# A change to a kernel

A Trainium2 kernel in Tile. Each change is traced through the code before it is run; then its result is given, and at the end why.

## The inputs

From the reference program:

~~~python
D_MODEL = 2048
BATCH = 1
SEQ = 256
DEPTH = 1
N_META = 16
GDN_HEADS = 16
GDN_DK = 128
GDN_DV = 128
CONV_K = 4
CHUNK = 64
FOX_HEADS = 16
FOX_DH = 128
Q_BLOCK = 128
D_FF = 4 * D_MODEL
NORM_EPS = 1e-6
GDN_QK = GDN_HEADS * GDN_DK
GDN_V = GDN_HEADS * GDN_DV
GDN_CONV_DIM = 2 * GDN_QK + GDN_V
FOX_W = FOX_HEADS * FOX_DH
IN_SPLITS = (GDN_CONV_DIM, GDN_V, GDN_HEADS, GDN_HEADS, 3 * FOX_W, FOX_HEADS, D_MODEL, D_MODEL)
N_IN = sum(IN_SPLITS)
IN_SPLIT_IDX = tuple(int(i) for i in np.cumsum(IN_SPLITS)[:-1])
kernel_name = "gdn_fox_gated_hybrid_block"
_drawn_inputs = setup_inputs
def setup_inputs(seed: int = 0) -> dict:
    key = jax.random.key(seed)
    ks = jax.random.split(key, 20)
    f32 = jnp.float32
    nrm = lambda k, shape, scale: jax.random.normal(k, shape, f32) * scale
    gain = lambda k, shape: 1.0 + 0.02 * jax.random.normal(k, shape, f32)
    x = nrm(ks[0], (BATCH, SEQ, D_MODEL), 1.0)
    meta_tokens = nrm(ks[1], (N_META, D_MODEL), 1.0)
    mix_norm_g = gain(ks[2], (DEPTH, D_MODEL))
    w_in = nrm(ks[3], (DEPTH, D_MODEL, N_IN), D_MODEL ** -0.5)
    conv_w = nrm(ks[4], (DEPTH, CONV_K, GDN_CONV_DIM), CONV_K ** -0.5)
    a_log = jnp.log(jax.random.uniform(ks[5], (DEPTH, GDN_HEADS), f32, 1.0, 16.0))
    dt = jnp.exp(jax.random.uniform(ks[6], (DEPTH, GDN_HEADS), f32, math.log(1e-3), math.log(1e-1)))
    dt_bias = dt + jnp.log(-jnp.expm1(-dt))
    gdn_norm_g = gain(ks[7], (DEPTH, GDN_DV))
    w_o_gdn = nrm(ks[8], (DEPTH, GDN_V, D_MODEL), GDN_V ** -0.5)
    fox_q_norm_g = gain(ks[9], (DEPTH, FOX_DH))
    fox_k_norm_g = gain(ks[10], (DEPTH, FOX_DH))
    fox_f_bias = jax.random.uniform(ks[11], (DEPTH, FOX_HEADS), f32, 3.0, 6.0)
    w_o_fox = nrm(ks[12], (DEPTH, FOX_W, D_MODEL), FOX_W ** -0.5)
    w_out = nrm(ks[13], (DEPTH, D_MODEL, D_MODEL), D_MODEL ** -0.5)
    mlp_norm_g = gain(ks[14], (DEPTH, D_MODEL))
    w_up = nrm(ks[15], (DEPTH, D_MODEL, D_FF), D_MODEL ** -0.5)
    w_down = nrm(ks[16], (DEPTH, D_FF, D_MODEL), D_FF ** -0.5)
    final_norm_g = gain(ks[17], (D_MODEL,))
    return {"x": x, "meta_tokens": meta_tokens, "mix_norm_g": mix_norm_g, "w_in": w_in,
            "conv_w": conv_w, "a_log": a_log, "dt_bias": dt_bias, "gdn_norm_g": gdn_norm_g,
            "w_o_gdn": w_o_gdn, "fox_q_norm_g": fox_q_norm_g, "fox_k_norm_g": fox_k_norm_g,
            "fox_f_bias": fox_f_bias, "w_o_fox": w_o_fox, "w_out": w_out, "mlp_norm_g": mlp_norm_g,
            "w_up": w_up, "w_down": w_down, "final_norm_g": final_norm_g}
def setup_inputs(seed=0):
    import zlib
    import numpy as np
    out = dict(_drawn_inputs(seed))
    spreads = {}
    factors = {'mix_norm_g': 4.657,
     'gdn_norm_g': 8.0,
     'fox_q_norm_g': 8.0,
     'fox_k_norm_g': 8.0,
     'mlp_norm_g': 12.695,
     'final_norm_g': 7.906}
    for name, (base, spread) in spreads.items():
        noise = np.random.default_rng([zlib.crc32(name.encode()), seed]).standard_normal(out[name].shape)
        drawn = base * np.exp(spread * noise) if base else spread * noise
        out[name] = __import__('jax').numpy.asarray(drawn.astype(out[name].dtype))
    for name, factor in factors.items():
        out[name] = (out[name] * factor).astype(out[name].dtype)
    return out
~~~

## The kernel

This version passes the check below. Parts that the changes do not touch are left out, as marked.

~~~python
from contextlib import ExitStack
import concourse.bass as bass
import concourse.tile as tile
from concourse import mybir
from concourse.masks import make_identity
from concourse._compat import with_exitstack
F32 = mybir.dt.float32
F32R = mybir.dt.float32r
BF16 = mybir.dt.bfloat16
AF = mybir.ActivationFunctionType
ALU = mybir.AluOpType
AX = mybir.AxisListType
P = 128
D = 2048
KT = D // P
NM = 16
T = NM + 256
H = 16
DFF = 4 * D
EPS = 1e-6
NEG = -1e30
LAST = 8
TMP_BUFS = {"t128": 10, "t272": 10, "t512": 4}
C_Q, C_K, C_V, C_Z = 0, 2048, 4096, 6144
C_B, C_FQ, C_FK, C_FV, C_F = 8192, 8224, 10272, 12320, 14368
C_GA, C_GB = 14384, 16432
@with_exitstack
def hybrid_block(ctx: ExitStack, tc: tile.TileContext, x, meta_tokens, mix_norm_g, w_in, conv_w, a_log,
# ... lines 29 to 31 left out
    xf = x.rearrange("b s d -> (b s) d")
    outf = out.rearrange("b s d -> (b s) d")
    win = w_in.rearrange("l k n -> (l k) n")
    wog = w_o_gdn.rearrange("l k n -> (l k) n")
    wof = w_o_fox.rearrange("l k n -> (l k) n")
# ... lines 37 to 39 left out
    const = ctx.enter_context(tc.tile_pool(name="const", bufs=1))
    big = ctx.enter_context(tc.tile_pool(name="big", bufs=6))
    heads = ctx.enter_context(tc.tile_pool(name="heads", bufs=16))
    tmp = ctx.enter_context(tc.tile_pool(name="tmp", bufs=1, reuse_waits="tile"))
    wraw = ctx.enter_context(tc.tile_pool(name="wraw", bufs=3))
    wspl = ctx.enter_context(tc.tile_pool(name="wspl", bufs=3))
    dram = ctx.enter_context(tc.tile_pool(name="dram", bufs=1, space=bass.MemoryType.DRAM))
    psA = ctx.enter_context(tc.tile_pool(name="psA", bufs=4, space=bass.MemoryType.PSUM))
    psS = ctx.enter_context(tc.tile_pool(name="psS", bufs=4, space=bass.MemoryType.PSUM))
    def tt(shape, name, dtype=F32):
        n = 1
        for d in shape[1:]:
            n *= d
        for size, tag in ((128, "t128"), (272, "t272"), (512, "t512")):
            if n <= size:
                return tmp.tile(shape, dtype, name=name, tag=tag, bufs=TMP_BUFS[tag])
        raise ValueError(n)
    def big_tile(shape, name, dtype=F32):
        return big.tile(shape, dtype, name=name, tag="big")
    def head_tile(name, dtype=F32):
        return heads.tile([P, 256], dtype, name=name, tag="head")
    def ps_tile():
        return psS.tile([P, 512], F32, name="ps", tag="ps")
    def acc_tile():
        return psA.tile([P, 512], F32, name="acc", tag="acc")
    act, dve, pe, pool = nc.scalar, nc.vector, nc.tensor, nc.gpsimd
    def acopy(out, in_, scale=1.0):
        act.activation(out=out, in_=in_, func=AF.Copy, scale=scale)
    def f(ap):
        return ap.bitcast(F32)
    tasks = []
    done = set()
    def pump():
        for g in list(tasks):
            try:
                next(g)
            except StopIteration:
                tasks.remove(g)
    def drain():
        while tasks:
            pump()
    def until(*names):
        while not all(n in done for n in names):
            yield
    def pause(n):
        for _ in range(n):
            yield
    def split(raw, nk, ncol):
        wh = wspl.tile([P, nk, ncol], F32R, name="wh", tag="wh")
        wl = wspl.tile([P, nk, ncol], F32R, name="wl", tag="wl")
        with tc.high_priority():
            acopy(wh, raw)
            dve.tensor_tensor(out=wl, in0=raw, in1=f(wh), op=ALU.subtract)
        return wh, wl
    ahead = []
    def load(wv, c0, ncol, k, per):
        raw = wraw.tile([P, per, ncol], F32, name="raw", tag="raw")
        nc.sync.dma_start(out=raw, in_=wv[:, k:k + per, c0:c0 + ncol])
        return raw
    def stream(w, c0, ncol, nkt, k0=0):
        per = 2048 // ncol
        wv = w.rearrange("(kt p) n -> p kt n", p=P)
        for a in range(0, nkt, per):
            half = per // 2
            cuts = (0, half, per)
            if ahead:
                raw = ahead.pop(0)
                if len(ahead):
                    cuts = (0, 2, 4, per)
            else:
                raw = load(wv, c0, ncol, k0 + a, per)
            for b, e in zip(cuts, cuts[1:]):
                wh, wl = split(raw[:, b:e, :], e - b, ncol)
                for i in range(e - b):
                    yield a + b + i, wh[:, i, :], wl[:, i, :]
    def part(m, kt, i, n0, n1):
        return m[kt // 8][:, kt % 8, i, n0:n1]
    def gemm_ws(w, c0, m, n0, n1):
        n = n1 - n0
        accs = [acc_tile(), acc_tile()]
        for kt, wh, wl in stream(w, c0, 256, KT):
            for c in range(2):
                s = slice(c * P, (c + 1) * P)
                o = accs[c][:, 0:n]
                if n <= 256:
                    pe.matmul(accs[c][:, 0:2 * n].rearrange("p (a n) -> p a n", a=2), wh[:, s],
                              m[kt // 8][:, kt % 8, :, n0:n1], start=(kt == 0), stop=False)
                else:
                    pe.matmul(o, wh[:, s], part(m, kt, 0, n0, n1), start=(kt == 0), stop=False)
                    pe.matmul(o, wh[:, s], part(m, kt, 1, n0, n1), start=False, stop=False)
                pe.matmul(o, wl[:, s], part(m, kt, 0, n0, n1), start=False, stop=(kt == KT - 1))
            pump()
        return accs
    def sum_parts(dst, acc):
        acopy(dst, acc[:, 256:512])
        dve.tensor_tensor(out=dst, in0=acc[:, 0:256], in1=dst, op=ALU.add)
    def gemm_ts(w, c0, lh, ll, nkt, k0=0, last=0, finish=None):
        accs = [acc_tile(), acc_tile()]
        def step(kt, wh, wl, t):
            a, b = lh(kt, t), ll(kt, t)
            pe.matmul(accs[t], a, wh, start=(kt == 0), stop=False)
            pe.matmul(accs[t], a, wl, start=False, stop=False)
            pe.matmul(accs[t], b, wh, start=False, stop=(kt == nkt - 1 - (last if t else 0)))
        for kt, wh, wl in stream(w, c0, 512, nkt, k0):
            for t in range(1 if kt >= nkt - last else 2):
                step(kt, wh, wl, t)
            pump()
        if last:
            finish(0, accs[0], 0, 512)
            finish(1, accs[1], 0, 512)
            for c in (0, 256):
                o = acc_tile()[:, 0:256]
                for kt, wh, wl in stream(w, c0 + c, 256, last, k0 + nkt - last):
                    a, b = lh(kt + nkt - last, 1), ll(kt + nkt - last, 1)
                    pe.matmul(o, a, wh, start=(kt == 0), stop=False)
                    pe.matmul(o, a, wl, start=False, stop=False)
                    pe.matmul(o, b, wh, start=False, stop=(kt == last - 1))
                finish(1, o, c, c + 256)
        return accs
    rs = const.tile([P, 3], F32, name="rs")
    dve.memset(rs, 1.0)
    nh = const.tile([P, 48], F32, name="nh")
    dve.memset(nh, -0.5)
    ph = const.tile([P, 48], F32, name="ph")
    dve.memset(ph, 0.5)
    ones = const.tile([P, P], F32, name="ones")
    dve.memset(ones, 1.0)
    ident = const.tile([P, P], F32, name="ident")
    make_identity(nc, ident)
    pa = tt([16, P], "pa")
    X = big_tile([P, 2, D], "X")
    Xm = big_tile([NM, D], "Xm")
    pb = tt([19, P], "pb")
    with tc.high_priority():
# ... lines 174 to 177 left out
        acopy(tt([P, 3], "wt"), rs)
        wv = win.rearrange("(kt p) n -> p kt n", p=P)
        xv = xf.rearrange("(t p) n -> p t n", p=P)
        for a, b in ((0, 2), (2, 4), (4, 8), (8, 12), (12, 16)):
            nc.sync.dma_start(out=X[:, :, a * P:b * P], in_=xv[:, :, a * P:b * P])
            if a == 0:
                nc.sync.dma_start(out=Xm, in_=meta_tokens)
            if a % 8 == 0:
                ahead.append(wraw.tile([P, 8, 256], F32, name="raw", tag="raw"))
            (nc.scalar if a < 8 else nc.sync).dma_start(out=ahead[-1][:, a % 8:a % 8 + b - a, :],
                                                        in_=wv[:, a:b, C_K:C_K + 256])
        nc.scalar.dma_start(out=pb[0:16], in_=mlp_norm_g.rearrange("l (a p) -> (l a) p", p=P))
        nc.scalar.dma_start(out=pb[16:17], in_=gdn_norm_g)
        nc.scalar.dma_start(out=pb[17:18], in_=fox_q_norm_g)
        nc.scalar.dma_start(out=pb[18:19], in_=fox_k_norm_g)
    ut = const.tile([P, P], F32, name="ut")
    pool.affine_select(out=ut, in_=ones, compare_op=ALU.is_ge, fill=0.0, base=0,
                       pattern=[[1, P]], channel_multiplier=-1)
    identb = const.tile([P, P], BF16, name="identb")
    dve.tensor_copy(out=identb, in_=ident)
    mask_up = const.tile([P, P], F32, name="mask_up")
    dve.tensor_scalar(out=mask_up, in0=ut, scalar1=-1.0, scalar2=-NEG, op0=ALU.add, op1=ALU.mult)
    maskb = const.tile([P, P], BF16, name="maskb")
# ... lines 201 to 203 left out
    def powc(out, in_, e):
        pool.tensor_tensor(out=out, in0=in_, in1=e, op=ALU.pow)
    pT = const.tile([P, 35], F32, name="pT")
    gqk = const.tile([P, 1], F32, name="gqk")
    ps = acc_tile()
    pe.transpose(out=ps[:, 0:16], in_=pa, identity=ident[:16, :16])
    dve.tensor_copy(out=pT[:, 0:16], in_=ps[:, 0:16])
    rp = const.tile([P, 3, 4], F32, name="rp")
    dve.memset(rp, 1.0)
    es = const.tile([P, 3], F32, name="es")
    RU = const.tile([P, T], F32, name="RU")
    def token_row(dst, cols):
        ps = ps_tile()
        n = 0
        for c, r in cols:
            rb = tt([P, P], "rb")
            dve.tensor_scalar(out=rb[:r], in0=ones[:r], scalar1=c, scalar2=None, op0=ALU.mult)
            pe.transpose(out=ps[:, n:n + r], in_=rb[:r], identity=ident[:r, :r])
            n += r
        acopy(dst, ps[:, 0:n])
    def row_scales():
        yield from pause(4)
        for i in range(4):
            q = slice(i * 512, (i + 1) * 512)
            act.activation(out=tt([NM, 512], "sq"), in_=Xm[:, q], func=AF.Square, accum_out=rp[:NM, 0, i:i + 1])
            act.activation(out=tt([P, 512], "sq"), in_=X[:, 0, q], func=AF.Square, accum_out=rp[:, 1, i:i + 1])
            dve.scalar_tensor_tensor(out=tt([P, 512], "sq"), in0=X[:, 1, q], scalar=1.0, in1=X[:, 1, q],
                                     op0=ALU.mult, op1=ALU.mult, accum_out=rp[:, 2, i:i + 1])
            yield
        dve.tensor_reduce(out=rs, in_=rp, axis=AX.X, op=ALU.add)
        dve.tensor_scalar(out=rs, in0=rs, scalar1=1.0 / D, scalar2=EPS, op0=ALU.mult, op1=ALU.add)
        dve.tensor_scalar(out=es, in0=rs, scalar1=EPS, scalar2=None, op0=ALU.mult)
        powc(rs, rs, nh[:, 0:3])
        yield
        token_row(RU, [(rs[:NM, 0:1], NM), (rs[:, 1:2], P), (rs[:, 2:3], P)])
        ps = ps_tile()
        pe.transpose(out=ps[:, 0:19], in_=pb, identity=ident[:19, :19])
        dve.tensor_copy(out=pT[:, 16:35], in_=ps[:, 0:19])
        dve.tensor_tensor(out=gqk, in0=pT[:, 33:34], in1=pT[:, 34:35], op=ALU.mult)
    u = [big_tile([P, 8, 2, T], f"u{i}", F32R) for i in range(2)]
    def prepare_u():
        for kt in range(KT):
            s = slice(kt * P, (kt + 1) * P)
            ps = ps_tile()
            pe.transpose(out=ps[:, 0:NM], in_=Xm[:, s], identity=ident[:NM, :NM])
            for t in range(2):
                pe.transpose(out=ps[:, NM + t * P:NM + (t + 1) * P], in_=X[:, t, s], identity=ident)
            g = pT[:, kt:kt + 1]
            with tc.high_priority():
                acopy(part(u, kt, 0, 0, T), ps[:, 0:T], scale=g)
                dve.scalar_tensor_tensor(out=part(u, kt, 1, 0, T), in0=ps[:, 0:T], scalar=g,
                                         in1=f(part(u, kt, 0, 0, T)), op0=ALU.mult, op1=ALU.subtract)
            yield
    tasks.append(prepare_u())
    for _ in range(2):
        pump()
    tasks.append(row_scales())
    cwT = const.tile([P, 4, 48], F32, name="cwT")
    bc = const.tile([P, 3, H], F32, name="bc")
    sm = const
    def small_columns():
        rawS = wraw.tile([P, KT, 48], F32, name="rawS", tag="raw")
        wv = win.rearrange("(kt p) n -> p kt n", p=P)
        nc.sync.dma_start(out=rawS[:, :, 0:32], in_=wv[:, :, C_B:C_B + 32])
        nc.sync.dma_start(out=rawS[:, :, 32:48], in_=wv[:, :, C_F:C_F + 16])
        pc = [tt([96, P], f"pc{i}") for i in range(2)]
        cwv = conv_w.rearrange("l t (c p) -> (l t c) p", p=P)
        for i in range(2):
            nc.sync.dma_start(out=pc[i], in_=cwv[i * 96:(i + 1) * 96, :])
        nc.sync.dma_start(out=bc[:, 0, :], in_=a_log.partition_broadcast(P))
        nc.sync.dma_start(out=bc[:, 1, :], in_=dt_bias.partition_broadcast(P))
        nc.sync.dma_start(out=bc[:, 2, :], in_=fox_f_bias.partition_broadcast(P))
        yield from pause(6)
        wh, wl = split(rawS, KT, 48)
        acc = acc_tile()
        for kt in range(KT):
            o = acc[:48, 0:T]
            pe.matmul(o, wh[:, kt, :], part(u, kt, 0, 0, T), start=(kt == 0), stop=False)
            pe.matmul(o, wh[:, kt, :], part(u, kt, 1, 0, T), start=False, stop=False)
            pe.matmul(o, wl[:, kt, :], part(u, kt, 0, 0, T), start=False, stop=(kt == KT - 1))
            if kt == 8:
                ps = ps_tile()
                for i in range(2):
                    pe.transpose(out=ps[:, i * 96:(i + 1) * 96], in_=pc[i], identity=ident[:96, :96])
                acopy(cwT.rearrange("p t c -> p (t c)"), ps[:, 0:192])
            if kt % 2:
                yield
        yield from gates(acc)
    gt = sm.tile([P, 3, 48], F32, name="gt")
    beta = sm.tile([P, 3, H], F32, name="beta")
    vv = sm.tile([P, 3, 32], F32, name="vv")
    ea = sm.tile([P, H], F32, name="ea")
    e1 = sm.tile([P, 3, 32], F32, name="e1")
    e2 = sm.tile([P, 3, 32], F32, name="e2")
    e3 = sm.tile([P, 3, 32], F32, name="e3")
    gl = sm.tile([P, 3, 32], F32, name="gl")
    G = sm.tile([P, 3, 32], F32, name="G")
    Gl = sm.tile([P, 2, H], F32, name="Gl")
    eGl = sm.tile([P, 2, H], F32, name="eGl")
    kds = sm.tile([P, 2, H], F32, name="kds")
    eG = sm.tile([P, 2, H], F32, name="eG")
    neG = sm.tile([P, 2, H], F32, name="neG")
    DTm = const.tile([NM, H, NM], F32, name="DTm")
    DT = big_tile([P, 2, H, P], "DT")
    def decay(dst, gcol, n):
        np_, nh_ = dst.partition_size(), dst.shape[1]
        if n == NM:
            dve.tensor_tensor(out=dst, in0=dst, op=ALU.subtract,
                              in1=gcol.rearrange("p (h o) -> p h o", o=1).broadcast_to([np_, nh_, n]))
            dve.tensor_tensor(out=dst, in0=dst, op=ALU.add,
                              in1=mask_up[:np_, 0:n].rearrange("p (o i) -> p o i", o=1).broadcast_to([np_, nh_, n]))
        for h in range(nh_ if n > NM else 0):
            dve.scalar_tensor_tensor(out=dst[:, h, :], in0=dst[:, h, :], scalar=gcol[:, h:h + 1],
                                     in1=mask_up[:np_, 0:n], op0=ALU.subtract, op1=ALU.add)
        act.activation(out=dst, in_=dst, func=AF.Exp)
    dG = dram.tile([32, T], F32, name="dG")
    def gates(acc):
        gs = tt([48, T], "cv")
        acopy(gs, acc[:48, 0:T])
        yield
        ps = ps_tile()
        pe.transpose(out=ps[:NM, 0:48], in_=gs[:, 0:NM], identity=ident[:48, :48])
        for t in range(2):
            pe.transpose(out=ps[:, 48 * (t + 1):48 * (t + 2)], in_=gs[:, NM + t * P:NM + (t + 1) * P],
                         identity=ident[:48, :48])
        dve.memset(gt, 0.0)
        dve.tensor_scalar(out=gt[:NM, 0, :], in0=ps[:NM, 0:48], scalar1=rs[:NM, 0:1], scalar2=None, op0=ALU.mult)
        dve.tensor_tensor(out=gt[:, 1:3, :], in0=ps[:, 48:144].rearrange("p (t c) -> p t c", t=2),
                          in1=rs[:, 1:3].rearrange("p (t o) -> p t o", o=1).broadcast_to([P, 2, 48]), op=ALU.mult)
        act.activation(out=beta, in_=gt[:, :, 0:H], func=AF.Sigmoid)
# ... lines 334 to 375 left out
        ps = ps_tile()
        pe.matmul(ps[:32, 0:NM], G[:NM, 0, :], ident[:NM, :NM], start=True, stop=True)
        for t in range(2):
            pe.matmul(ps[:32, NM + t * P:NM + (t + 1) * P], G[:, 1 + t, :], ident, start=True, stop=True)
        grow = tt([32, T], "th")
        dve.tensor_copy(out=grow, in_=ps[:32, 0:T])
        pool.dma_start(out=dG, in_=grow)
        pool.dma_start(out=DTm, in_=dG[0:H, 0:NM].partition_broadcast(NM))
        for t in range(2):
            pool.dma_start(out=DT[:, t], in_=dG[0:H, NM + t * P:NM + (t + 1) * P].partition_broadcast(P))
        yield from pause(30)
        decay(DTm, G[:NM, 0, 0:H], NM)
        for t in range(2):
            for hq in range(0, H, 4):
                yield from pause(2)
                decay(DT[:, t, hq:hq + 4], G[:, 1 + t, hq:hq + 4], P)
        done.add("DT")
    tasks.append(small_columns())
    def conv_silu(dst, acc, ct, n, lead):
        w = [cwT[:, k, ct:ct + 1] for k in range(4)]
        ca, cv = tt([P, T], "ca"), tt([P, T], "cv")
        m = n - lead
        with tc.high_priority():
            dve.tensor_tensor(out=ca[:, 0:n], in0=acc[:, 0:n], in1=RU[:, T - n:T], op=ALU.mult)
            acopy(cv[:, 0:m], ca[:, lead:n], scale=w[3])
            for d in range(1, 4):
                off = max(0, d - lead)
                dve.scalar_tensor_tensor(out=cv[:, off:m], in0=ca[:, lead + off - d:n - d], scalar=w[3 - d],
                                         in1=cv[:, off:m], op0=ALU.mult, op1=ALU.add)
        act.activation(out=dst, in_=cv[:, 0:m], func=AF.Silu)
    kT = big_tile([P, H, T], "kT")
    XT = big_tile([P, H, 2, P], "XT")
    XTm = const.tile([P, H, NM], F32, name="XTm")
    pool.memset(XTm, 0.0)
    ssk = sm.tile([P, 3, H], F32, name="ssk")
    dve.memset(ssk, 1.0)
    cst = sm.tile([P, 3, H], F32, name="cst")
    nrk = sm.tile([P, 3, H], F32, name="nrk")
    chunks = ((0, NM), (NM, NM + P), (NM + P, T))
    def trans3(dst, src):
        pe.transpose(out=dst[:NM, 0:P], in_=src[:, 0:NM], identity=ident)
        for t in range(2):
            pe.transpose(out=dst[:, (1 + t) * P:(2 + t) * P], in_=src[:, NM + t * P:NM + (t + 1) * P], identity=ident)
    def sumsq3(ps, dst, h):
        jk = tt([P, P], "jk")
        act.activation(out=jk[:NM], in_=ps[:NM, 0:P], func=AF.Square, accum_out=dst[:NM, 0, h:h + 1])
        for t in range(2):
            act.activation(out=jk, in_=ps[:, (1 + t) * P:(2 + t) * P], func=AF.Square,
                           accum_out=dst[:, 1 + t, h:h + 1])
    XT3 = XT.rearrange("p h t i -> p (h t) i")
    HT = 2 * H
    q = [slice(32 * b, 32 * b + 32) for b in range(4)]
    lo, hi = slice(0, 64), slice(64, 128)
    def identity(Y, n):
        pool.memset(Y, 0.0)
        pool.memset(Y.rearrange("p a b -> p (a b)")[:, ::n + 1], 1.0)
    def substitute(N, Y, W, n, np_):
        for c in range(n - 1, 0, -1):
            w = n - c
            wv_ = W[:, 0:c * w].rearrange("p (a b) -> p a b", a=c)
            i = dve.tensor_tensor(out=wv_, in0=N[:, 0:c, c:c + 1].broadcast_to([np_, c, w]),
                                  in1=Y[:, c:c + 1, c:n].broadcast_to([np_, c, w]), op=ALU.mult)
            if c == n - 1:
                tc.keep_in_program_order(i)
            dve.tensor_tensor(out=Y[:, 0:c, c:n], in0=Y[:, 0:c, c:n], in1=wv_, op=ALU.subtract)
            if c % 2 == 0:
                yield
    def invert():
        I = big_tile([P, 4352], "I")
        N3 = I[:, 0:1024].rearrange("p (r c) -> p r c", c=32)
        Y3 = I[:, 1024:2048].rearrange("p (r c) -> p r c", c=32)
        YT = I[:, 2048:4096].rearrange("p (a c) -> p a c", c=64)
        dA = dram.tile([4, HT, 32, 32], F32, name="dA")
        for b in range(4):
            nc.sync.dma_start(out=dA[b].rearrange("a r c -> r a c"), in_=XT3[q[b], :, q[b]])
        nc.sync.dma_start(out=N3, in_=dA.rearrange("b a r c -> (b a) r c"))
        identity(Y3, 32)
        yield from pause(18)
        yield from substitute(N3, Y3, I[:, 4096:4352], 32, P)
        dve.tensor_copy(out=N3, in_=Y3.rearrange("p a b -> p b a"))
        dY = dram.tile([2, 4, HT, 32, 32], F32, name="dY")
        nc.sync.dma_start(out=dY[0].rearrange("b a r c -> (b a) r c"), in_=Y3)
        nc.sync.dma_start(out=dY[1].rearrange("b a r c -> (b a) r c"), in_=N3)
        pool.memset(YT[0:32, :, 32:64], 0.0)
        for b in range(4):
            nc.sync.dma_start(out=XT3[q[b], :, q[b]], in_=dY[0, b].rearrange("a r c -> r a c"))
            if b < 3:
                cs = slice(32, 64) if b == 1 else slice(0, 32)
                nc.sync.dma_start(out=YT[q[b], :, cs], in_=dY[1, b].rearrange("a r c -> r a c"))
        yield from pause(16)
        B1 = I[:, 0:1024].rearrange("p (a c) -> p a c", c=32)
        for j in range(2):
# ... lines 468 to 491 left out
        for j in range(4):
# ... lines 493 to 497 left out
            acopy(B2[hi, js, :], ps[hi])
            yield from pause(2)
        for j in range(4):
            js = slice(8 * j, 8 * j + 8)
# ... lines 502 to 505 left out
            acopy(XT3[lo, js, hi], ps[lo], scale=-1.0)
            yield from pause(2)
        done.add("XT")
    def invert_meta():
        dAm = dram.tile([NM, H, NM], F32, name="dAm")
# ... lines 511 to 513 left out
        Ym = tt([H, NM, NM], "Ym")
        identity(Ym, NM)
        yield from pause(18)
        yield from substitute(Nm, Ym, tt([H, 128], "Wm"), NM, H)
        dYm = dram.tile([H, NM, NM], F32, name="dYm")
        pool.dma_start(out=dYm, in_=Ym)
        pool.dma_start(out=XTm[:NM], in_=dYm.rearrange("h j i -> j h i"))
        yield from pause(8)
        done.add("XTm")
    def key_pair(hp, accs):
        for c in range(2):
            h = 2 * hp + c
            conv_silu(kT[:, h, :], accs[c], 16 + h, T, 0)
        yield from pause(4)
        yield from until("DT")
        pss = []
        for c in range(2):
# ... lines 531 to 537 left out
            jk = tt([P, P], "jk")
            dve.scalar_tensor_tensor(out=jk[:NM, 0:NM], in0=ps[:NM, 256:256 + NM], scalar=1.0, in1=ident[:NM, :NM],
                                     op0=ALU.mult, op1=ALU.mult, accum_out=ssk[:NM, 0, h:h + 1])
            for t in range(2):
                dve.scalar_tensor_tensor(out=jk, in0=ps[:, t * P:(t + 1) * P], scalar=1.0, in1=ident,
                                         op0=ALU.mult, op1=ALU.mult, accum_out=ssk[:, 1 + t, h:h + 1])
            pss.append(ps)
# ... lines 545 to 563 left out
    QF = []
    RQ = sm.tile([P, H, 2], F32, name="RQ")
    def fox_queries(hp, accs):
        for c in range(2):
            QF.append(head_tile("qf"))
            sum_parts(QF[2 * hp + c], accs[c])
        yield from pause(2)
        for h in range(2 * hp, 2 * hp + 2):
            ps = ps_tile()
            for t in range(2):
                pe.transpose(out=ps[:, t * P:(t + 1) * P], in_=QF[h][:, t * P:(t + 1) * P], identity=ident)
            for t in range(2):
                jk = tt([P, P], "jk")
                act.activation(out=jk, in_=ps[:, t * P:(t + 1) * P], func=AF.Square, accum_out=RQ[:, h, t:t + 1])
        yield from pause(2)
        r = RQ[:, 2 * hp:2 * hp + 2, :]
        dve.scalar_tensor_tensor(out=r, in0=es[:, 1:3].rearrange("p (o t) -> p o t", o=1).broadcast_to([P, 2, 2]),
# ... lines 581 to 583 left out
    for c in "kkkkfkkkfkffffff":
        if c == "k":
            tasks.append(key_pair(nk, gemm_ws(win, C_K + nk * 256, u, 0, T)))
            nk += 1
        else:
            tasks.append(fox_queries(nf, gemm_ws(win, C_FQ + nf * 256, u, NM, T)))
            nf += 1
    QT = big_tile([P, H, 256], "QT")
    ssq = sm.tile([P, 2, H], F32, name="ssq")
    oss = sm.tile([P, 2, H], F32, name="oss")
    def query_pair(hp, accs):
# ... lines 595 to 597 left out
        for c in range(2):
            conv_silu(dst[c], accs[c], 2 * hp + c, 260, 4)
        yield from pause(4)
        if "XT" not in done:
            yield from until("XT")
            for c in range(2):
                acopy(QT[:, 2 * hp + c, :], dst[c])
        ps = ps_tile()
# ... lines 606 to 618 left out
    vms = [const.tile([P, P], F32, name=f"vm{i}") for i in range(2)]
    ptms = [const.tile([P, 256], F32, name=f"ptm{i}") for i in range(2)]
# ... lines 621 to 623 left out
    def value_head(h, acc):
# ... lines 625 to 631 left out
        ps = ps_tile()
        trans3(ps, vt)
        vm, kdm, ym = vms[h % 2], kdms[h % 2], yms[h % 2]
        V = tt([P, 2, P], "V")
# ... lines 636 to 638 left out
        ps = ps_tile()
        pe.transpose(out=ps[:NM, 0:P], in_=kT[:, h, 0:NM], identity=ident)
        pe.transpose(out=ps[:, P:2 * P], in_=kk[0], identity=ident)
        acopy(kdm[:NM], ps[:NM, 0:P], scale=kds[:NM, 0, h:h + 1])
        kd = tt([P, P], "kd")
        acopy(kd, ps[:, P:2 * P], scale=kds[:, 1, h:h + 1])
        yield from pause(pace)
        ps = ps_tile()
        pe.matmul(ps[:NM, 0:P], XTm[:, h, :], vm, start=True, stop=True)
        acopy(ym[:NM], ps[:NM, 0:P])
        ps = ps_tile()
# ... lines 650 to 652 left out
        for t in range(2):
            dve.scalar_tensor_tensor(out=kq[:, t, :], in0=ps[:, t * P:(t + 1) * P],
                                     scalar=cst[:, 1 + t, h:h + 1], in1=DT[:, t, h, :],
                                     op0=ALU.mult, op1=ALU.mult)
        yield from pause(pace)
        ps = ps_tile()
        pe.matmul(ps[:, 0:P], kdm, ym, start=True, stop=True)
        S = tt([P, P], "S")
        acopy(S, ps[:, 0:P])
        yield from pause(pace)
        for t in range(2):
            ps = ps_tile()
# ... lines 665 to 669 left out
            acopy(o[:, t, h, :], ps[:, P:2 * P], scale=eG[:, t, h:h + 1])
            yield from pause(pace)
            ps = ps_tile()
            pe.matmul(ps[:, 0:P], XT[:, h, t, :], rhs, start=True, stop=True)
            y = tt([P, P], "y")
            acopy(y, ps[:, 0:P])
            yield from pause(pace)
            ps = ps_tile()
            if t == 0:
                pe.matmul(ps[:, P:2 * P], kd, y, start=True, stop=True)
            pe.matmul(ps[:, 0:P], kq[:, t, :], y, start=True, stop=True)
            if t == 0:
# ... lines 682 to 684 left out
                S = S2
            dve.tensor_tensor(out=o[:, t, h, :], in0=ps[:, 0:P], in1=o[:, t, h, :], op=ALU.add)
            jk = tt([P, P], "jk")
            act.activation(out=jk, in_=o[:, t, h, :], func=AF.Square, accum_out=oss[:, t, h:h + 1])
            yield from pause(pace)
        if h == H - 1:
            done.add("v")
    for hp in range(H // 2):
        accs = gemm_ws(win, C_V + hp * 256, u, 0, T)
        for c in range(2):
            tasks.append(value_head(2 * hp + c, accs[c]))
# ... lines 696 to 698 left out
    NC = big_tile([P, H, T], "NC")
    pool.dma_start(out=NC, in_=dG[H:2 * H, :].partition_broadcast(P))
    RK = big_tile([P, H, T], "RK")
    ssf = sm.tile([P, 3, H], F32, name="ssf")
    dve.memset(ssf, 1.0)
    dR = dram.tile([H, T], F32, name="dR")
    def fox_keys(hp, accs):
# ... lines 706 to 712 left out
        for c in range(2):
            acopy(kf[:, 2 * hp + c, :], src[c])
        yield from pause(2)
        for c in range(2):
            h = 2 * hp + c
            ps = ps_tile()
            trans3(ps, kf[:, h, :])
            sumsq3(ps, ssf, h)
        yield from pause(2)
        if hp % 2:
            h4 = slice(2 * hp - 2, 2 * hp + 2)
# ... lines 724 to 727 left out
            powc(rk, rk, nh[:, 0:12].rearrange("p (a b) -> p a b", a=3))
            yield from pause(8)
            ps = ps_tile()
            pe.matmul(ps[:4, 0:NM], rk[:NM, 0, :], ident[:NM, :NM], start=True, stop=True)
            for t in range(2):
                pe.matmul(ps[:4, NM + t * P:NM + (t + 1) * P], rk[:, 1 + t, :], ident, start=True, stop=True)
            rrow = tt([4, T], "rrow")
            dve.tensor_copy(out=rrow, in_=ps[:4, 0:T])
            pool.dma_start(out=dR[h4], in_=rrow)
            pool.dma_start(out=RK[:, h4, :], in_=dR[h4].partition_broadcast(P))
            yield from pause(8)
            for h in range(2 * hp - 2, 2 * hp + 2):
                dve.scalar_tensor_tensor(out=kf[:, h, :], in0=kf[:, h, :], scalar=gqk, in1=RK[:, h, :],
# ... lines 741 to 743 left out
    for hp in range(H // 2):
        accs = gemm_ws(win, C_FK + hp * 256, u, 0, T)
        tasks.append(fox_keys(hp, accs))
    ybh = big_tile([P, H, 256], "ybh", F32R)
# ... lines 748 to 750 left out
    def fox_head(h, acc):
# ... lines 752 to 754 left out
        ps = ps_tile()
# ... lines 756 to 762 left out
        for t in range(2):
# ... lines 764 to 766 left out
            act.activation(out=tl[:, rng[t]], in_=tl[:, rng[t]], func=AF.Exp, bias=nm[:, t:t + 1],
                           accum_out=su[:, t:t + 1])
        yield from pause(2)
        ps = ps_tile()
        trans3(ps, vt)
# ... lines 772 to 778 left out
        for t in range(2):
            dve.tensor_scalar(out=tl[:, rng[t]], in0=tl[:, rng[t]], scalar1=su[:, t:t + 1], scalar2=None,
                              op0=ALU.mult)
        yield from pause(4)
        ps, ps2 = ps_tile(), ps_tile()
        pe.transpose(out=ps[:, 0:128], in_=tl[:, 16:144], identity=ident)
        pe.transpose(out=ps[:, 128:256], in_=tl[:, 160:288], identity=ident)
        pe.transpose(out=ps[:, 256:384], in_=tl[:, 288:416], identity=ident)
        pe.transpose(out=ps2[:NM, 0:128], in_=tl[:, 0:16], identity=ident)
        pe.transpose(out=ps2[:NM, 128:256], in_=tl[:, 144:160], identity=ident)
        pt = tt([P, 384], "pt")
        acopy(pt, ps[:, 0:384])
        dve.tensor_copy(out=ptm[:NM], in_=ps2[:NM, 0:256])
        yield from pause(2)
        ps = ps_tile()
        pe.matmul(ps[:, 0:256], vn[:, 0, :], pt[:, 0:256], start=True, stop=False)
# ... lines 795 to 799 left out
    for hp in range(H // 2):
        accs = gemm_ws(win, C_FV + hp * 256, u, 0, T)
        for c in range(2):
            tasks.append(fox_head(2 * hp + c, accs[c]))
    drain()
    fac = sm.tile([P, 2, H], F32, name="fac")
# ... lines 806 to 808 left out
    def u_t(i):
        return lambda kt, t: part(u, kt, i, NM + t * P, NM + (t + 1) * P)
    def cols(m):
        return lambda kt, t: m[:, kt, t * P:(t + 1) * P]
# ... lines 813 to 815 left out
    for n in range(4):
        accs = gemm_ts(win, C_Z + n * 512, u_t(0), u_t(1), KT)
        yy = []
        for t in range(2):
# ... lines 820 to 829 left out
        for i in range(2):
            ps = ps_tile()
            for j in range(2):
                for t in range(2):
                    pe.transpose(out=ps[:, (2 * j + t) * P:(2 * j + t + 1) * P],
                                 in_=yy[t][:, (2 * i + j) * P:(2 * i + j + 1) * P], identity=ident)
            hs = slice(4 * n + 2 * i, 4 * n + 2 * i + 2)
            psv = ps.rearrange("p (h t) -> p h t", h=2)
            acopy(yah[:, hs, :], psv, scale=gdn_g)
            dve.scalar_tensor_tensor(out=yal[:, hs, :], in0=psv, scalar=gdn_g, in1=f(yah[:, hs, :]),
                                     op0=ALU.mult, op1=ALU.subtract)
    mT = big_tile([P, KT, 256], "mT")
    def to_T(dst, src, n, scale=None):
        for i in range(2):
            ps = ps_tile()
            for j in range(2):
                for t in range(2):
                    pe.transpose(out=ps[:, (2 * j + t) * P:(2 * j + t + 1) * P],
                                 in_=src[t][:, (2 * i + j) * P:(2 * i + j + 1) * P], identity=ident)
            psv = ps.rearrange("p (h t) -> p h t", h=2)
            hs = slice(4 * n + 2 * i, 4 * n + 2 * i + 2)
            if scale is None:
                acopy(dst[:, hs, :], psv)
            else:
                for j in range(2):
                    k = 4 * n + 2 * i + j
                    hi_, lo_ = part(dst, k, 0, 0, 256), part(dst, k, 1, 0, 256)
                    acopy(hi_, psv[:, j, :], scale=scale(k))
                    dve.scalar_tensor_tensor(out=lo_, in0=psv[:, j, :], scalar=scale(k), in1=f(hi_),
                                             op0=ALU.mult, op1=ALU.subtract)
    for n in range(4):
        accs = gemm_ts(win, C_GA + n * 512, u_t(0), u_t(1), KT)
        sga = []
        for t in range(2):
            sg = tt([P, 512], "sga")
            act.activation(out=sg, in_=accs[t], func=AF.Sigmoid, scale=rs[:, 1 + t:2 + t])
            sga.append(sg)
        accs = gemm_ts(wog, n * 512, cols(yah), cols(yal), KT)
        for t in range(2):
            dve.tensor_tensor(out=sga[t], in0=accs[t], in1=sga[t], op=ALU.mult)
        accs = gemm_ts(win, C_GB + n * 512, u_t(0), u_t(1), KT)
        sgb = []
        for t in range(2):
            sg = tt([P, 512], "sg")
            act.activation(out=sg, in_=accs[t], func=AF.Sigmoid, scale=rs[:, 1 + t:2 + t])
            sgb.append(sg)
        accs = gemm_ts(wof, n * 512, cols(ybh), lambda kt, t: ybl[kt][:, t * P:(t + 1) * P], KT)
        for t in range(2):
            dve.tensor_tensor(out=sgb[t], in0=accs[t], in1=sgb[t], op=ALU.mult)
            dve.tensor_tensor(out=sgb[t], in0=sga[t], in1=sgb[t], op=ALU.add)
        to_T(mT, sgb, n)
    mh = big_tile([P, KT, 256], "mh", F32R)
    ml = big_tile([P, KT, 256], "ml", F32R)
    for k in range(0, KT, 2):
        acopy(mh[:, k:k + 2, :], mT[:, k:k + 2, :])
        dve.tensor_tensor(out=ml[:, k:k + 2, :], in0=mT[:, k:k + 2, :], in1=f(mh[:, k:k + 2, :]), op=ALU.subtract)
    hm = big_tile([P, 2, D], "hm")
    for t in range(2):
        nc.sync.dma_start(out=hm[:, t, :], in_=xf[t * P:(t + 1) * P, :])
    v = [big_tile([P, 8, 2, 256], f"v{i}", F32R) for i in range(2)]
    mss = sm.tile([P, 2, 4], F32, name="mss")
    for n in range(4):
        accs = gemm_ts(wot, n * 512, cols(mh), cols(ml), KT)
        ns = slice(n * 512, (n + 1) * 512)
        for t in range(2):
            dve.tensor_tensor(out=hm[:, t, ns], in0=accs[t], in1=hm[:, t, ns], op=ALU.add)
            jk = tt([P, 512], "sg")
            act.activation(out=jk, in_=hm[:, t, ns], func=AF.Square, accum_out=mss[:, t, n:n + 1])
        to_T(v, [hm[:, t, ns] for t in range(2)], n, lambda k: pT[:, 16 + k:17 + k])
    def rstd(ss, name, n):
        r = sm.tile([P, n], F32, name=name)
        dve.tensor_reduce(out=r, in_=ss, axis=AX.X, op=ALU.add)
        dve.tensor_scalar(out=r, in0=r, scalar1=1.0 / D, scalar2=EPS, op0=ALU.mult, op1=ALU.add)
        powc(r, r, nh[:, 0:n])
        return r
    r2 = rstd(mss, "r2", 2)
    RB = RU[:, 0:256]
    token_row(RB, [(r2[:, t:t + 1], P) for t in range(2)])
    fss = sm.tile([P, 2, 4], F32, name="fss")
    for a in range(2):
        h1h = [big_tile([P, 16, 256], f"h1h{i}", F32R) for i in range(2)]
        h1l0 = big_tile([P, 16, 256], "h1l", F32R)
        h1l = [h1l0[:, k, :] for k in range(16)]
        for fp in range(16):
            accs = gemm_ws(wup, a * 4096 + fp * 256, v, 0, 256)
            for c in range(2):
                k = 2 * fp + c
                t1 = tt([P, 256], "t1")
                sum_parts(t1, accs[c])
                dve.scalar_tensor_tensor(out=t1, in0=t1, scalar=0.0, in1=RB, op0=ALU.max, op1=ALU.mult)
                act.activation(out=t1, in_=t1, func=AF.Square)
                acopy(h1h[k // 16][:, k % 16, :], t1)
                if k >= 16:
                    h1l.append(head_tile("h1l", F32R))
                dve.tensor_tensor(out=h1l[k], in0=t1, in1=f(h1h[k // 16][:, k % 16, :]), op=ALU.subtract)
        if a == 1:
            gF = big_tile([P, D], "gF")
            pool.dma_start(out=gF, in_=final_norm_g.rearrange("(o d) -> o d", o=1).partition_broadcast(P))
        def high(kt, t):
            return h1h[kt // 16][:, kt % 16, t * P:(t + 1) * P]
        def low(kt, t):
            return h1l[kt][:, t * P:(t + 1) * P]
        if a == 0:
            for n in range(4):
                accs = gemm_ts(wdn, n * 512, high, low, 32)
                ns = slice(n * 512, (n + 1) * 512)
                for t in range(2):
                    dve.tensor_tensor(out=hm[:, t, ns], in0=accs[t], in1=hm[:, t, ns], op=ALU.add)
            continue
        def residual(t, c0, c1, acc, ss):
            ns = slice(c0, c1)
            dve.tensor_tensor(out=hm[:, t, ns], in0=acc, in1=hm[:, t, ns], op=ALU.add)
            jk = tt([P, 512], "sg")[:, 0:c1 - c0]
            act.activation(out=jk, in_=hm[:, t, ns], func=AF.Square, accum_out=ss)
        def gain(t, c0, c1):
            dve.tensor_tensor(out=hm[:, t, c0:c1], in0=hm[:, t, c0:c1], in1=gF[:, c0:c1], op=ALU.mult)
        part_ss = [sm.tile([P, 1], F32, name=f"ps{t}") for t in range(2)]
        def finish(t, acc, c0, c1):
            with tc.high_priority():
                if t == 1 and c1 - c0 == 512:
                    dve.tensor_tensor(out=hm[:, t, 1536:D], in0=acc, in1=hm[:, t, 1536:D], op=ALU.add)
                    return
                ss = fss[:, t, 3:4] if c0 == 0 else part_ss[0]
                residual(t, 1536 + c0, 1536 + c1, acc, ss)
                if c1 < 512 or t == 0:
                    r = part_ss[1]
                    dve.tensor_reduce(out=r, in_=fss[:, t:t + 1, :], axis=AX.X, op=ALU.add)
                    dve.tensor_scalar(out=r, in0=r, scalar1=1.0 / D, scalar2=EPS, op0=ALU.mult, op1=ALU.add)
                    gain(t, 1536 + c0, 1536 + c1)
                    if t == 1:
                        return
                else:
                    r = sm.tile([P, 1], F32, name="rl")
                    dve.scalar_tensor_tensor(out=r, in0=ss, scalar=1.0 / D, in1=part_ss[1], op0=ALU.mult, op1=ALU.add)
                powc(r, r, nh[:, 0:1])
                if t == 1:
                    gain(t, 1536 + c0, 1536 + c1)
                for n in (0, 1, 2, 3):
                    ns = slice(n * 512, (n + 1) * 512)
                    if n == 1:
                        acopy(hm[:, t, ns], hm[:, t, ns], scale=r)
                    else:
                        dve.tensor_scalar(out=hm[:, t, ns], in0=hm[:, t, ns], scalar1=r, scalar2=None, op0=ALU.mult)
                    (nc.scalar if n == 1 else nc.sync).dma_start(out=outf[t * P:(t + 1) * P, ns], in_=hm[:, t, ns])
        for n in range(4):
            accs = gemm_ts(wdn, n * 512, high, low, 32, k0=32, last=LAST if n == 3 else 0, finish=finish)
            if n < 3:
                for t in range(2):
                    residual(t, n * 512, (n + 1) * 512, accs[t], fss[:, t, n:n + 1])
                    gain(t, n * 512, (n + 1) * 512)
_INS = ['x', 'meta_tokens', 'mix_norm_g', 'w_in', 'conv_w', 'a_log', 'dt_bias', 'gdn_norm_g', 'w_o_gdn',
        'fox_q_norm_g', 'fox_k_norm_g', 'fox_f_bias', 'w_o_fox', 'w_out', 'mlp_norm_g', 'w_up', 'w_down',
        'final_norm_g']
def kernel(**inputs):
    import numpy as _np
    import concourse.bacc as _bacc
    import concourse.tile as _tile
    from concourse import mybir as _mybir
    from concourse.bass_utils import run_bass_kernel_spmd as _run
    nc = _bacc.Bacc("TRN2", target_bir_lowering=False, num_devices=1)
    arrays, args = {}, []
    for name in _INS:
        a = _np.ascontiguousarray(inputs[name])
        arrays[f"in_{name}_dram"] = a
        args.append(nc.dram_tensor(f"in_{name}_dram", a.shape, _mybir.dt.from_np(a.dtype), kind="ExternalInput").ap())
    args.append(nc.dram_tensor("out_0_dram", (1, 256, 2048), _mybir.dt.float32, kind="ExternalOutput").ap())
    with _tile.TileContext(nc, schedule_with_timeline_sim=True) as tc:
        hybrid_block(tc, *args)
    r = _run(nc, [arrays], core_ids=[0])
    return r.results[0]["out_0_dram"]
~~~

## The check

Each version is built for the chip and then run in the instruction-level simulator with its race detector on. The run must end, and the outputs must be finite and agree with the reference within bounds. A version can fail by a data race, a semaphore race, a deadlock, NaN or inf, wrong values, a read of memory that it has not written, or a refusal by the build. The simulator fills memory that was never written with NaN and refuses most reads of bytes that still belong to an earlier tile. Tile gives a tile its slot at its first write; tiles of one tag take their slots in the order in which the code first writes them, while other ready work may be reordered; a deadlock over slots is found when the kernel is built. The race detector takes semaphore waits and drains, with what follows from them, as order. Queue order serves between TensorE's matmuls and transposes, except in the row-tile case below; on another engine it does not order a compute instruction's write after an earlier compute instruction's read, whatever the distance. It also counts as data races, when nothing orders them, two engines on one PSUM bank and 32-partition quadrant, reads included; two matmuls from different row tiles of one tiling mode into one bank and quadrant; and two Pool instructions in which different Q7 cores both read or both write the same 16 partitions, the cores being counted from each operand's start partition. A wait on an engine's compute instruction covers its earlier compute instructions. Most reads of SBUF or PSUM bytes last written under another tensor's name are refused, padding included.

## Change 1, to the kernel above

~~~diff
--- before.py
+++ after.py
@@ -262,10 +262,6 @@
     bc = const.tile([P, 3, H], F32, name="bc")
     sm = const
     def small_columns():
-        rawS = wraw.tile([P, KT, 48], F32, name="rawS", tag="raw")
-        wv = win.rearrange("(kt p) n -> p kt n", p=P)
-        nc.sync.dma_start(out=rawS[:, :, 0:32], in_=wv[:, :, C_B:C_B + 32])
-        nc.sync.dma_start(out=rawS[:, :, 32:48], in_=wv[:, :, C_F:C_F + 16])
         pc = [tt([96, P], f"pc{i}") for i in range(2)]
         cwv = conv_w.rearrange("l t (c p) -> (l t c) p", p=P)
         for i in range(2):
@@ -273,7 +269,16 @@
         nc.sync.dma_start(out=bc[:, 0, :], in_=a_log.partition_broadcast(P))
         nc.sync.dma_start(out=bc[:, 1, :], in_=dt_bias.partition_broadcast(P))
         nc.sync.dma_start(out=bc[:, 2, :], in_=fox_f_bias.partition_broadcast(P))
-        yield from pause(6)
+        yield from pause(12)
+        ps = ps_tile()
+        for i in range(2):
+            pe.transpose(out=ps[:, i * 96:(i + 1) * 96], in_=pc[i], identity=ident[:96, :96])
+        acopy(cwT.rearrange("p t c -> p (t c)"), ps[:, 0:192])
+        rawS = wraw.tile([P, KT, 48], F32, name="rawS", tag="raw")
+        wv = win.rearrange("(kt p) n -> p kt n", p=P)
+        nc.sync.dma_start(out=rawS[:, :, 0:32], in_=wv[:, :, C_B:C_B + 32])
+        nc.sync.dma_start(out=rawS[:, :, 32:48], in_=wv[:, :, C_F:C_F + 16])
+        yield from pause(10)
         wh, wl = split(rawS, KT, 48)
         acc = acc_tile()
         for kt in range(KT):
@@ -281,11 +286,6 @@
             pe.matmul(o, wh[:, kt, :], part(u, kt, 0, 0, T), start=(kt == 0), stop=False)
             pe.matmul(o, wh[:, kt, :], part(u, kt, 1, 0, T), start=False, stop=False)
             pe.matmul(o, wl[:, kt, :], part(u, kt, 0, 0, T), start=False, stop=(kt == KT - 1))
-            if kt == 8:
-                ps = ps_tile()
-                for i in range(2):
-                    pe.transpose(out=ps[:, i * 96:(i + 1) * 96], in_=pc[i], identity=ident[:96, :96])
-                acopy(cwT.rearrange("p t c -> p (t c)"), ps[:, 0:192])
             if kt % 2:
                 yield
         yield from gates(acc)
@@ -943,7 +943,7 @@
             act.activation(out=jk, in_=hm[:, t, ns], func=AF.Square, accum_out=ss)
         def gain(t, c0, c1):
             dve.tensor_tensor(out=hm[:, t, c0:c1], in0=hm[:, t, c0:c1], in1=gF[:, c0:c1], op=ALU.mult)
-        part_ss = [sm.tile([P, 1], F32, name=f"ps{t}") for t in range(2)]
+        part_ss = [sm.tile([P, 1], F32, name=f"part{t}") for t in range(3)]
         def finish(t, acc, c0, c1):
             with tc.high_priority():
                 if t == 1 and c1 - c0 == 512:
@@ -952,7 +952,7 @@
                 ss = fss[:, t, 3:4] if c0 == 0 else part_ss[0]
                 residual(t, 1536 + c0, 1536 + c1, acc, ss)
                 if c1 < 512 or t == 0:
-                    r = part_ss[1]
+                    r = part_ss[1 + t]
                     dve.tensor_reduce(out=r, in_=fss[:, t:t + 1, :], axis=AX.X, op=ALU.add)
                     dve.tensor_scalar(out=r, in0=r, scalar1=1.0 / D, scalar2=EPS, op0=ALU.mult, op1=ALU.add)
                     gain(t, 1536 + c0, 1536 + c1)
@@ -960,7 +960,7 @@
                         return
                 else:
                     r = sm.tile([P, 1], F32, name="rl")
-                    dve.scalar_tensor_tensor(out=r, in0=ss, scalar=1.0 / D, in1=part_ss[1], op0=ALU.mult, op1=ALU.add)
+                    dve.scalar_tensor_tensor(out=r, in0=ss, scalar=1.0 / D, in1=part_ss[2], op0=ALU.mult, op1=ALU.add)
                 powc(r, r, nh[:, 0:1])
                 if t == 1:
                     gain(t, 1536 + c0, 1536 + c1)
@@ -970,7 +970,7 @@
                         acopy(hm[:, t, ns], hm[:, t, ns], scale=r)
                     else:
                         dve.tensor_scalar(out=hm[:, t, ns], in0=hm[:, t, ns], scalar1=r, scalar2=None, op0=ALU.mult)
-                    (nc.scalar if n == 1 else nc.sync).dma_start(out=outf[t * P:(t + 1) * P, ns], in_=hm[:, t, ns])
+                    (nc.scalar if n == 1 and t == 1 else nc.sync).dma_start(out=outf[t * P:(t + 1) * P, ns], in_=hm[:, t, ns])
         for n in range(4):
             accs = gemm_ts(wdn, n * 512, high, low, 32, k0=32, last=LAST if n == 3 else 0, finish=finish)
             if n < 3:
~~~

### Trace

1. The diff, hunk by hunk.
 - `small_columns` start: the `rawS` tile (pool `wraw`, tag "raw", 3 slots) and its two sync loads leave the start; `pc` and `bc` loads stay.
 - `pause(6)` becomes `pause(12)`. Then come a `ps_tile`, two transposes of `pc`, the ACT copy into `cwT`, the `rawS` loads and `pause(10)`.
 - The `kt == 8` block with those transposes is removed.
 - `part_ss` becomes three [P,1] tiles named `part0..part2` in `const`.
 - In `finish`, `r = part_ss[1 + t]`, and the last step reads `part_ss[2]`.
 - The store for `n == 1` with `t == 0` moves from the ACT queue to sync.

2. Who writes `cwT` before `conv_silu` reads it? Count pumps from the first `gemm_ws`, one per kt, 16 per gemm. `small_columns` yields in pumps 1 to 12 and resumes in pump 13 (kt 12 of gemm 0), where `acopy(cwT..., ps[:, 0:192])` is traced. `key_pair(0)` is appended after pump 16 and calls `conv_silu` in pump 17. Before the change the copy came in pump 11. The write still precedes the first read, and Tile draws the dependency. The two transposes fill columns 0:96 and 96:192, all that is read.

3. Do the `pc` tiles, now held until pump 13, choke tag "t128" (10 slots)? Printed tiles up to there are `pa`, `wt`, `pb`, `pc0`, `pc1`, and three `rb` from `token_row` in pump 10: eight. `key_pair`'s `jk` tiles come only after `until("DT")`. Both `pc` have been read by then.

4. Slots of "raw". Before: ahead0, ahead1, rawS, gemm 1 loads. Now, in pump 13, gemm 0 is in its second block, so ahead0 and ahead1 have been popped and no further `load` was traced. `rawS` is still third and takes the free third slot. Its `split` is in pump 23 (ten yields, pumps 13 to 22). Gemm 1's loads at a=0 (before pump 17) and a=8 (before pump 25) reuse the slots of ahead0 and ahead1, whose splits were traced in gemm 0. Gemm 2's load comes after pump 32, after `rawS` was split. No load waits for a release that is traced later.

5. Slots of "wh"/"wl", three each. In pump 23 (gemm 1, kt 6) one pair belongs to kt 4..7, `rawS` takes a second, kt 8..11 the third. The pair for kt 12..15 needs kt 4..7, whose matmuls end before pump 25. `rawS`'s pair is freed by the matmuls of kt 14 and 15 in pump 30. The PE instructions that free it read only `rawS` data and `u`, so no cycle arises through what they read; the slot of the accumulator they write is taken up in step 6. `u` is complete by pump 14, before the first of these matmuls.

6. Accumulators: psA has four slots, and this is the tight place. Could gemm 2's two accumulators wait on something traced after them? Order of first writes on printed lines: the transposed `pa`, g0 a/b, g1 a/b, small's `acc` in pump 23, g2 a/b at kt 0 after pump 32. When small starts, `key_pair(0)` read g0's pair in pump 17, so slots are free. Small's matmul pairs occupy pumps 23 to 30; `gates` runs `acopy(gs, acc[:48, 0:T])` in pump 31. Gemm 2 begins with g1's pair still held, since `key_pair(1)` starts in pump 33. Two slots remain: one from g0, and small's, whose reader was traced in pump 31. Two pumps later it would have been a cycle; as written there is room.

7. The later end of `gates`. It starts in pump 31 instead of 15, so "DT" arrives about 16 pumps later: pump 78 at the earliest against 62, plus yields in lines 334 to 375, which are left out. In the old version pairs 0, 1 and 2 (started in pumps 17, 33, 49) already waited together; now pair 3 (65) joins. Their psS use: were two banks per pair held across a yield, three pairs would already need six of four slots in the version that passes, so the tiles must be given back within the pair's turn. A fourth pair then adds only another turn. Part of `key_pair` is left out, and this argument does not depend on guessing it.

8. Does this delay reach `query_pair`, which holds `dst` until "XT"? The last `k` in `"kkkkfkkkfkffffff"` is the tenth gemm, so `key_pair(7)` starts in pump 161, far beyond 80. Every pair is needed for the inversion, so its start is set by that pair and not by "DT", as far as printed lines show.

9. Tag "big", six slots. `DT` may now be first written after `kT` (pump 17): X, Xm, u0, u1, kT, DT are six tiles in six slots. `XT` is seventh and follows `until("DT")`; X is last read by `prepare_u` in pump 14. The reordering is harmless.

10. `part_ss`. `finish(0, ..., 0, 512)`: t=0, `ss = fss[:, 0, 3:4]`, `r = part_ss[1]`, reduce, scale, `powc`, four scalings. `finish(1, ..., 0, 512)` only adds. `finish(1, o, 0, 256)`: `ss = fss[:, 1, 3:4]`, `r = part_ss[2]` gets sum/D + EPS, then return. `finish(1, o, 256, 512)`: `ss = part_ss[0]`, then `rl = ss/D + part_ss[2]`. The index 1 + t and the literal 2 agree, and each tile is written first. Names are unique, and separate slots follow the name, as `vm{i}` tiles that live together show.

11. Space: printed pools give 6×17408 + 16×1024 + 24192 + 3×8192 + 6×4096 = 194176 bytes; the Trainium skill's SBUF page puts usable space near 208 KiB, 212992. The printed constants come to roughly 15.7 kB, some lines being left out, so an exact total cannot be formed. The growth is one padded [P,1] tile, about 32 bytes.

12. The store on sync: `(nc.scalar if n == 1 and t == 1 else nc.sync)`. The ACT scaling of `hm[:, 0, 512:1024]` now feeds a DMA on another queue; Tile places that wait. The Trainium skill's DMA page says plain copies may be issued from either queue, and the target rows and columns of `outf` are disjoint.

13. Weighing: no certain fault came up. The riskiest new access is small's `acc` across gemms 1 and 2, closed by the `acopy(gs, acc[:48, 0:T])` in pump 31, ahead of gemm 2. The remaining doubt lies in unprinted parts of the delayed tasks and a thin space margin. The forecast is that the version passes.

Verdict before the run: it passes the check (chance of passing: 89 in 100).

### Result

The version passed the check. It also gave the right result on a Trainium2 chip.

## Why change 1 passed

A near version read memory that it had not written, or went out of bounds:

~~~text
RuntimeError: Attempt to read data for sbuf tensor cwT_161 (id: 29) accessed memory that's uninitialized
~~~

From that version to this one:

~~~diff
--- before.py
+++ after.py
@@ -263,9 +263,4 @@
     sm = const
     def small_columns():
-        yield from pause(14)
-        rawS = wraw.tile([P, KT, 48], F32, name="rawS", tag="raw")
-        wv = win.rearrange("(kt p) n -> p kt n", p=P)
-        nc.sync.dma_start(out=rawS[:, :, 0:32], in_=wv[:, :, C_B:C_B + 32])
-        nc.sync.dma_start(out=rawS[:, :, 32:48], in_=wv[:, :, C_F:C_F + 16])
         pc = [tt([96, P], f"pc{i}") for i in range(2)]
         cwv = conv_w.rearrange("l t (c p) -> (l t c) p", p=P)
@@ -275,5 +270,14 @@
         nc.sync.dma_start(out=bc[:, 1, :], in_=dt_bias.partition_broadcast(P))
         nc.sync.dma_start(out=bc[:, 2, :], in_=fox_f_bias.partition_broadcast(P))
-        yield from pause(8)
+        yield from pause(12)
+        ps = ps_tile()
+        for i in range(2):
+            pe.transpose(out=ps[:, i * 96:(i + 1) * 96], in_=pc[i], identity=ident[:96, :96])
+        acopy(cwT.rearrange("p t c -> p (t c)"), ps[:, 0:192])
+        rawS = wraw.tile([P, KT, 48], F32, name="rawS", tag="raw")
+        wv = win.rearrange("(kt p) n -> p kt n", p=P)
+        nc.sync.dma_start(out=rawS[:, :, 0:32], in_=wv[:, :, C_B:C_B + 32])
+        nc.sync.dma_start(out=rawS[:, :, 32:48], in_=wv[:, :, C_F:C_F + 16])
+        yield from pause(10)
         wh, wl = split(rawS, KT, 48)
         acc = acc_tile()
@@ -283,9 +287,4 @@
             pe.matmul(o, wh[:, kt, :], part(u, kt, 1, 0, T), start=False, stop=False)
             pe.matmul(o, wl[:, kt, :], part(u, kt, 0, 0, T), start=False, stop=(kt == KT - 1))
-            if kt == 8:
-                ps = ps_tile()
-                for i in range(2):
-                    pe.transpose(out=ps[:, i * 96:(i + 1) * 96], in_=pc[i], identity=ident[:96, :96])
-                acopy(cwT.rearrange("p t c -> p (t c)"), ps[:, 0:192])
             if kt % 2:
                 yield
~~~

Tile draws dependencies in the order in which the code traces accesses, so the easiest break was `cwT` being read before its write was traced. Pumps counted from the first `gemm_ws`, 16 per call, settle it. `key_pair(0)` is appended after pump 16 and its `conv_silu` reads `cwT[:, k, ct:ct + 1]` in pump 17. With `yield from pause(12)` at the start, `small_columns` resumes in pump 13 and traces both transposes and `acopy(cwT.rearrange("p t c -> p (t c)"), ps[:, 0:192])`, four pumps before that read.

The near version ran `pause(14)`, then `pause(8)`, and began its matmuls in pump 23. Two kt per pump put its `if kt == 8:` copy in pump 27, ten pumps after the read. No earlier write existed to wait for, and the simulator reported `cwT_161` uninitialized. The message names the tensor but not the reader; `conv_silu` of the first key pair is likely. Moving the copy ahead of the `rawS` loads separates it from the late matmuls, which now start in pump 23 too. The rule comes from the Tile notes and the code, and the message confirms it.

The trace in hindsight. The forecast was right. Step 2 decided it: copy in pump 13, read in pump 17, both recounted as correct. Step 13 instead ranked "small's `acc` across gemms 1 and 2" as the riskiest access, while the near run broke on `cwT`. Step 6's "Two pumps later it would have been a cycle" is false: `acopy(gs, acc[:48, 0:T])` needs small's matmuls, not gemm 2, so later tracing alone closes no cycle (not run). For the same reason step 7's "so the tiles must be given back within the pair's turn" does not follow: a reader traced after a yield can still run before another pair's first write, so the earlier pass does not show when the banks are released. Steps 7 and 8 rest partly on left-out lines of `gates` and `key_pair`; the pass settles those doubts for this version.

To carry over. When a generator task's pauses change or a block moves inside it, count the pumps to the write of each tile that another task reads, and compare with the pump that traces the first read.
